# A change to a kernel

A Trainium2 kernel in raw Bass. Each change is traced through the code before it is run; then its result is given, and at the end why.

## The inputs

From the reference program:

~~~python
D_MODEL = 1024
BATCH = 1
SEQ = 256
DEPTH = 2
DEC_BATCH = 8
DEC_SEQ = 1
PAST_LEN = 1024
PAGE_SIZE = 128
HEAD_DIM = 64
MOBA_HEADS = 8
NSA_HEADS = 8
NSA_KV_HEADS = 2
NSA_GROUP = NSA_HEADS // NSA_KV_HEADS
ATTN_HEADS = MOBA_HEADS + NSA_HEADS
MOBA_BLOCK = 256
MOBA_TOPK = 3
CMP_BLOCK = 32
CMP_HIDDEN = 2 * HEAD_DIM
SEL_BLOCK = 64
SEL_TOPK = 16
WINDOW = 512
WIN_QBLOCK = 128
Q_CHUNK = 16
NUM_BUCKETS = 32
MAX_DISTANCE = 128
S5_GROUP_CH = 16
S5_GROUPS = D_MODEL // S5_GROUP_CH
S5_STATE = 64
DT_MIN = 0.001
DT_MAX = 0.1
D_FF = 4 * D_MODEL
N_ATTN_LAYERS = (DEPTH + 1) // 2
N_SSM_LAYERS = DEPTH // 2
MOBA_W = MOBA_HEADS * HEAD_DIM
NSA_Q_W = NSA_HEADS * HEAD_DIM
NSA_KV_W = NSA_KV_HEADS * HEAD_DIM
IN_COLS = 3 * MOBA_W + NSA_Q_W + 6 * NSA_KV_W + 3 * NSA_HEADS
SCALE = HEAD_DIM ** -0.5
EPS = 1e-6
kernel_name = "moba_nsa_s5_hybrid_step"
~~~

The reference program's inputs, by name, type and shape:

~~~text
x_prompt: float32 [1, 256, 1024]
x_sample: float32 [8, 1, 1024]
cache_moba_kv: float32 [1, 80, 128, 2, 8, 64]
cache_nsa_kv: float32 [1, 80, 128, 4, 2, 64]
state_nsa_win: float32 [1, 8, 512, 2, 2, 64]
state_s5: float32 [1, 8, 2, 64, 64]
page_table: int32 [8, 8]
c_prompt: float32 [1, 1024]
c_sample: float32 [8, 1024]
rel_bias: float32 [32, 16]
attn_norm_g: float32 [1, 1024]
attn_ada_w: float32 [1, 1024, 3072]
attn_ada_b: float32 [1, 3072]
attn_w_in: float32 [1, 1024, 2840]
attn_qk_g: float32 [1, 6, 64]
nsa_cmp_pos: float32 [1, 2, 32, 64]
nsa_cmp_w1: float32 [1, 2, 2048, 128]
nsa_cmp_w2: float32 [1, 2, 128, 64]
attn_w_out: float32 [1, 1024, 1024]
ssm_norm_g: float32 [1, 1024]
ssm_ada_w: float32 [1, 1024, 3072]
ssm_ada_b: float32 [1, 3072]
s5_a_re: float32 [1, 64, 64]
s5_a_im: float32 [1, 64, 64]
s5_log_dt: float32 [1, 64]
s5_b_re: float32 [1, 64, 64, 16]
s5_b_im: float32 [1, 64, 64, 16]
s5_c_re: float32 [1, 64, 16, 64]
s5_c_im: float32 [1, 64, 16, 64]
s5_d: float32 [1, 1024]
s5_w_glu: float32 [1, 1024, 2048]
mlp_norm_g: float32 [2, 1024]
mlp_ada_w: float32 [2, 1024, 3072]
mlp_ada_b: float32 [2, 3072]
mlp_w1: float32 [2, 1024, 4096]
mlp_w2: float32 [2, 4096, 1024]
~~~

## The kernel

This version passes the check below. Parts that the changes do not touch are left out, as marked.

~~~python
from contextlib import ExitStack
import concourse.bass as bass
from concourse import mybir
F32 = mybir.dt.float32
I32 = mybir.dt.int32
ALU = mybir.AluOpType
ACT = mybir.ActivationFunctionType
AX = mybir.AxisListType.X
DS = bass.DynSlice
P = 128
D = 1024
KC = D // P
TP, TS = 256, 8
T = TP + TS
PAST, PAGE = 1024, 128
PAGES = PAST // PAGE
# ... lines 17 to 20 left out
MQ, MK, MV, NQ, KCMP, VCMP, KSEL, VSEL, KWIN, VWIN, GATE = 0, 512, 1024, 1536, 2048, 2176, 2304, 2432, 2560, 2688, 2816
# ... lines 22 to 33 left out
C_ID, C_MB, C_G, C_DM, C_AM, C_NI, C_MC, C_OM, C_GT, C_JM, C_SL, C_ALL = 0, 128, 130, 138, 146, 150, 154, 162, 226, 290, 294, 303
TWO_PI_A, TWO_PI_B, TWO_PI_C = 6.28125, 0.0019350051879882812, 3.019916050561733e-07
ROUND = 12582912.0
def at(ap, *dims):
    return bass.AP(tensor=ap.tensor, offset=ap.offset, ap=[list(ap.ap[0])] + [list(d) for d in dims])
# ... lines 39 to 44 stand in the diff
def panel_full(seq):
    return 16 * (seq // SLOTS + 1)
def mlp_full(n):
# ... lines 48 to 50 left out
KVS = 8
KV_CMP, KV_MK, KV_MV, KV_SK, KV_WK, KV_SV, KV_WV, KV_END = 0, 32, 96, 160, 176, 184, 200, 208
def kv_full_value(seq):
    total = 0
    for n in range(seq % KVS, seq + 1, KVS):
        total += 32 if n < KV_MK else 64 if KV_SK <= n < KV_WK or KV_SV <= n < KV_WV else 16
    return total
class Signals:
    def __init__(self, sem):
# ... lines 60 to 67 left out
        self.small_tr = sem("small_tr")
# ... lines 69 to 82 left out
        self.mods_ready = sem("mods_ready")
# ... lines 84 to 116 left out
        self.l_done = sem("l_done")
        self.pv_done = sem("pv_done")
        self.osum_ready = sem("osum_ready")
# ... lines 120 to 124 left out
        self.cp_ready = sem("cp_ready")
# ... lines 126 to 139 left out
        self.dve_step = sem("dve_step")
# ... lines 141 to 175 left out
        self.win_log = sem("win_log")
        self.bias_nsa = sem("bias_nsa")
# ... lines 178 to 187 left out
def program(nc, I, O):
    scratch = nc.dram_tensor("toeplitz_rows", [16, 384], F32).ap()
    with ExitStack() as ctx:
# ... lines 191 to 198 left out
        ones = sb("ones", [P, P])
        cst = sb("cst", [P, C_ALL])
# ... lines 201 to 208 left out
        def take(n, rows=P):
            a = arena[0:rows, used[0]:used[0] + n]
            used[0] += n
            return a
        z = take(2 * IN_COLS).rearrange("p (t c) -> p t c", t=2)
        zs = take(IN_COLS, TS)
        kv = take(KVS * 512).rearrange("p (s c) -> p s c", s=KVS)
        pbuf = take(2304)
        qb = take(8 * 512).rearrange("p (b c) -> p b c", b=8)
        bias = take(8 * 256).rearrange("p (h k) -> p h k", h=8)
        kvc = take(512)
        qkT = take(2048)
        qkg = take(384).rearrange("p (i d) -> p i d", i=6)
# ... lines 222 to 229 stand in the diff
        nmin, lrow, wrow = take(8), take(8), take(8)
        ssc, cw, m16, l16, s4 = take(8), take(16), take(16), take(16), take(256, 8)
        pcT = take(512, 8)
        dm, gt, s32 = take(8), take(8), take(32)
# ... lines 234 to 242 left out
        sqf = sq[:, :, :].rearrange("p k t -> p (k t)")
# ... lines 244 to 249 left out
        zs_part = qkT[:, 0:1024].rearrange("p (i c) -> p i c", i=2)
        hs32 = pbuf[:, 2048:2304].rearrange("p (k b) -> p k b", k=KC)
        pairs = arena[:, 0:8192]
# ... lines 253 to 259 stand in the diff
        actT = take(32 * T).rearrange("p (f t) -> p f t", f=32)
        BT = take(LAG * 2048).rearrange("p (e r k n) -> p e r k n", e=4, r=2, k=8)
        cosT = take(NT * STEPS).rearrange("p (e k t) -> p e k t", e=4, k=8)
        sinT = take(NT * STEPS).rearrange("p (e k t) -> p e k t", e=4, k=8)
# ... lines 264 to 287 left out
        X = arena[:, 0:NT * 2 * (STEPS + 1)].rearrange("p (q r t) -> p q r t", q=NT, r=2)
# ... lines 289 to 293 left out
        psum = ctx.enter_context(nc.psum_tensor("psum", [P, 8, 512], F32))
        bank = [psum[:, i, :] for i in range(8)]
        N = Signals(sem)
        ring_full = [sem(f"ring_full{i}") for i in range(SLOTS)]
        mlp_full_at = [sem(f"mlp_full{i}") for i in range(SLOTS)]
        kv_full = [sem(f"kv_full{i}") for i in range(KVS)]
        kv_free = [sem(f"kv_free{i}") for i in range(KVS)]
        block = ctx.enter_context(nc.Block())
        def pages_at(first, n):
            _, values = nc.values_load_multi_w_load_instructions(pt[0:1, DS(first, n)], [mybir.EngineType.SP], min_val=0, max_val=POOL - 1)
            return [DS(v, 1) for v in values]
        toeplitz = [bass.AP(tensor=scratch.tensor, offset=h0_ * 384, ap=[[1, P], [384, 8], [1, 256]]) for h0_ in (0, 8)]
        @block.sync
        def _(sp):
            sp.dma_start(pt[:], I["page_table"].rearrange("b (o p) -> o (b p)", o=1)).then_inc(N.c_loaded, 16)
            sp.dma_start(crow[0:1, :], I["c_prompt"]).then_inc(N.c_loaded, 16)
            sp.dma_start(crow[1:9, :], I["c_sample"]).then_inc(N.c_loaded, 16)
            sp.dma_start(cst[:], I["c_cst"]).then_inc(N.c_loaded, 16)
            for t in range(2):
                sp.dma_start(xrow[t], I["x_prompt"][0, t * P:(t + 1) * P, :]).then_inc(N.x_loaded, 16)
            sp.dma_start(xrow[2], I["x_sample"].rearrange("b t d -> (b t) d")).then_inc(N.x_loaded, 16)
# ... lines 315 to 329 left out
            for dst, src in small:
                sp.dma_start(dst, src).then_inc(N.small_loaded, 16)
            sp.wait_ge(N.c_loaded, 64)
            moba = I["cache_moba_kv"][0].rearrange("n p a h d -> n p (a h d)")
            nsa = I["cache_nsa_kv"][0].rearrange("n p a h d -> n p (a h d)")
            def moba_units(first, col, runs):
                with sp.Fori(0, TS) as r:
                    found = runs(r)
                    for j in range(KVS):
# ... lines 339 to 360 stand in the diff
                        found = pages_at(r * 16 + u * 2, 8)
                    sp.wait_ge(kv_free[u], r + 1)
                    for g in range(2):
                        sp.dma_start(kv[:, u, 256 * g:256 * g + 256], nsa[found[2 * (u % 4) + g], :, 0:256].rearrange("n p c -> (n p) c")
                                     ).then_inc(kv_full[u], 16)
            cmp_units(0)
            cmp_units(1)
            sp.wait_ge(N.bias_ev, 1)
            sp.dma_start(scratch, tz).then_inc(N.tz_stored, 16)
            sp.wait_ge(N.tz_stored, 16)
# ... lines 371 to 385 stand in the diff
                (s5row[:, 0, :], I["s5_a_re"][0].rearrange("(q j) n -> q (j n)", j=2)),
                (s5row[:, 1, :], I["s5_a_im"][0].rearrange("(q j) n -> q (j n)", j=2)),
# ... lines 388 to 397 left out
            for n, (dst, src) in enumerate(loads):
                sp.dma_start(dst, src).then_inc(N.s5_rows_loaded if n < 4 else N.s5_loaded, 16)
            sp.dma_start(O["win_sample"][0, :, 0:511].rearrange("b t a k d -> b (t a k d)"),
                         I["state_nsa_win"][0, :, 1:512].rearrange("b t a k d -> b (t a k d)")).then_inc(N.y_stored, 16)
            sp.wait_ge(N.fin_ev, 2)
            sp.dma_start(O["s5_prompt"][0, 0].rearrange("r (q j) n -> (r q) (j n)", j=2), finrow[0:64, 0, :]).then_inc(N.y_stored, 16)
            sp.dma_start(O["s5_sample"][0].rearrange("(a b) r (q j) n -> (b r q) a (j n)", b=2, j=2), finrow[:, 1:5, :]).then_inc(N.y_stored, 16)
            for t in range(3):
                sp.wait_ge(N.y_out_ev, 2 * (t + 1))
                dst = O["y_prompt"][0, t * P:(t + 1) * P, :] if t < 2 else O["y_sample"].rearrange("b t d -> (b t) d")
                sp.dma_start(dst, yrow[0:P if t < 2 else TS, t, :]).then_inc(N.y_stored, 16)
            sp.wait_ge(N.y_stored, 16 * 6)
        @block.gpsimd
        def _(pool):
            nc.gpsimd.memset(ones[:], 1.0).then_inc(N.ones_made, 1)
# ... lines 413 to 482 left out
        def max_of(br):
            return bank[4][:, 128:264] if br in (1, 2) else bank[2][:, 0:136]
# ... lines 485 to 492 stand in the diff
            return late1[:, i % 2]
        GROUPS = ((0, 16, 0), (NQ, 8, 16), (KSEL, 2, 24), (KWIN, 2, 26))
# ... lines 495 to 499 left out
        def _(pe):
# ... lines 501 to 507 left out
            def x_turn():
                pe.wait_ge(N.x_loaded, 48)
                for k in range(KC):
                    if k >= 2:
                        pe.wait_ge(N.x_ev, k - 1)
                    for t in range(3):
                        rows = P if t < 2 else TS
                        last = tr(bank[2 + k % 2][:, P * t:P * t + rows], xrow[t][:, P * k:P * k + P], rows)
                    last.then_inc(N.x_tr, 1)
            def small_turn():
# ... lines 518 to 520 left out
                tr(bank[6][:, 136:168], posrow, 32).then_inc(N.small_tr, 1)
# ... lines 522 to 556 left out
            def squares_part(n, k):
                cols = TP if n else T
# ... lines 559 to 561 left out
                if k == KC - 1:
                    if n:
                        pe.wait_ge(N.x_ready, n)
                        for g in range(4):
                            rows = slice(32 * g, 32 * g + 32)
# ... lines 567 to 643 left out
            for p in range(6):
# ... lines 645 to 653 left out
                for t in range(2):
# ... lines 655 to 660 left out
                    if t == 0:
                        pe.wait_ge(N.zs_rows, p + 1)
                        mm(samples[0:TS, 0:w], cst[:, C_SL:C_SL + TS], zs_part[:, p % 2, 0:w], start=True, stop=True).then_inc(N.zs_sum, 1)
# ... lines 664 to 681 left out
            mm(bank[0][:, 0:512], ones[:], s_raw, start=True, stop=True).then_inc(N.gate_sum, 1)
# ... lines 683 to 691 left out
            pe.wait_ge(N.cmp_ev, 4 * KVS + 1)
# ... lines 693 to 705 left out
            own_m, own_s, own_w = own[:, 0:64], own[:, 64:128], own[:, 128:192]
            def sums_max(br, last_dim, mine):
                pe.wait_ge(N.mx_in, br + 1)
                out = max_of(br)
                last = tr(out[0:64, 0:P], last_dim)
                if mine is not None:
                    last = tr(out[0:64, P:P + 8], mine, 8)
                last.then_inc(N.mx_tr, 1)
            def sums_spread(br):
                pe.wait_ge(N.mx_diag, br + 1)
                mm(spread_of(br), ones[0:64, :], diag, start=True, stop=True).then_inc(N.mx_bc, 1)
# ... lines 717 to 732 stand in the diff
            sums(0, own_m)
            def p_of(half, b4, pg):
                return pbuf[:, 1024 * half + 256 * b4 + 32 * pg:1024 * half + 256 * b4 + 32 * pg + 32]
            def moba_pv(r):
                for j in range(KVS):
                    seq, half, pg = KV_MV + KVS * r + j, j % 2, 4 * (r % 2) + j // 2
                    rows = slice(64 * half + 32 * (pg % 2), 64 * half + 32 * (pg % 2) + 32)
                    pe.wait_ge(kv_full[seq % KVS], kv_full_value(seq))
                    mm(bank[5][rows, 0:512], p_of(half, r // 2, pg), kv[:, seq % KVS, :],
                       start=(r == 0 and pg < 2), stop=(r == 7 and pg == 7)).then_inc(kv_free[seq % KVS], 1)
# ... lines 743 to 745 left out
            pe.wait_ge(N.mods_ready, 2)
# ... lines 747 to 778 left out
            def pair_rest(i):
# ... lines 780 to 791 left out
                if i >= 4:
# ... lines 793 to 798 left out
                    rows = slice(64 * (h % 2), 64 * (h % 2) + 64)
# ... lines 800 to 803 left out
                for pr in range(2):
                    if i < 4:
                        rows, v = slice(64 * pr, 64 * pr + 64), MV + 64 * (2 * i + pr)
                        first, final = True, True
                    else:
                        v = (VSEL, VWIN)[pr] + 64 * (h // 4)
                        first, final = False, pr == 1
# ... lines 811 to 814 left out
            def pair_step(i, first, end):
                if i < end:
                    pair_scores(i)
                if i > first:
                    pair_rest(i - 1)
            pe.wait_ge(N.qk_ev, 4)
            pe.wait_ge(N.kc_copied, 1)
            pe.wait_ge(N.mods_ready, 3)
# ... lines 823 to 831 left out
            last.then_inc(N.pv_done, 1)
            def turn_keys(n):
                seq = KV_SK + n
                pe.wait_ge(kv_full[seq % KVS], kv_full_value(seq))
                if n >= 2:
                    pe.wait_ge(N.keys_ev, n - 1)
                for x in range(4):
                    last = tr(bank[2 + n % 2][:, P * x:P * x + P], kv[:, seq % KVS, P * x:P * x + P])
                    if x == 0 and n:
                        last.then_inc(kv_free[(seq - 1) % KVS], 1)
                last.then_inc(N.keys_tr, 1)
            def score_keys(n):
                pe.wait_ge(N.keys_ev, n + 1)
                for x in range(4):
                    i = 4 * n + x
                    b, out = (i // 8, bank[6][:, 8 * i:8 * i + 8]) if n < 16 else (n - 16, bank[1][:, 8 * i - 256:8 * i - 248])
                    for g in range(4):
                        rows = slice(32 * g, 32 * g + 32)
                        last = mm(out[rows, :], keysT[:, n % 2, P * x + 32 * g:P * x + 32 * g + 32], qT[:, b, :], start=True, stop=True)
                        if n == 23 and x == g == 0:
                            last.then_inc(kv_free[(KV_SK + n) % KVS], 1)
                last.then_inc(N.keys_mm, 1)
            pe.wait_ge(N.zs_normed, 1)
            for h in range(NSA_H):
                last = mm(bank[0][64 * (h // GRP):64 * (h // GRP) + 64, 8 * h:8 * h + 8], zs[:, NQ + HD * h:NQ + HD * h + HD],
# ... lines 857 to 863 stand in the diff
                    pe.wait_ge(N.osum_ready, 1)
                    for c in range(4):
                        last = mm(bank[0][:, 8 * c:8 * c + 8], omoba[:, P * c:P * c + P], gt, start=True, stop=True)
# ... lines 867 to 878 left out
                elif n == 7:
                    pe.wait_ge(N.kcp_ev, 1)
                    sums_max(1, s_cs, None)
                elif n == 8:
                    sums_spread(1)
# ... lines 884 to 891 stand in the diff
                    ada(3, bank[0:1], bank[7], first=i, end=i + 1)
                if n == 19:
                    sums_max(2, m1, own_s)
# ... lines 895 to 910 left out
            pe.wait_ge(N.win_log, 1)
            pe.wait_ge(N.ada_row, 6 * 4)
            for h in range(NSA_H):
                r = slice(64 * (h % 2), 64 * (h % 2) + 64)
                for t in range(2):
                    last = mm(bank[h % 2][:, (t * 4 + h // 2) * 8:(t * 4 + h // 2) * 8 + 8],
# ... lines 917 to 952 stand in the diff
            for i in range(2):
                seq = SEQ["w_out"] + i
# ... lines 955 to 1069 left out
            def states_in(half):
                pe.wait_ge(N.u_ready, 1 + 2 * half)
                for kk in range(4):
                    for e in range(4):
                        for r in range(2):
                            c = TP * r + STEPS * kk
                            for g in range(4):
                                rows = slice(32 * g, 32 * g + 32)
# ... lines 1078 to 1082 left out
            def y_of(k):
                out = y_bank(k)
                for d in range(LAG - 1):
                    for e in range(4):
                        rows = slice(32 * e, 32 * e + 32)
# ... lines 1088 to 1104 left out
            for k in range(KC):
                for r in range(2):
                    for e in range(4):
                        c = 64 * k + 32 * r + 8 * e
                        for g in range(4):
                            rows = slice(32 * g, 32 * g + 32)
# ... lines 1111 to 1150 left out
            for t in range(3):
                rows = P if t < 2 else TS
# ... lines 1153 to 1157 left out
        def _(act):
            step = [0]
            def then(ins):
                step[0] += 1
                ins.then_inc(N.act_step, 1)
                act.wait_ge(N.act_step, step[0])
# ... lines 1164 to 1235 left out
            for p in range(6):
# ... lines 1237 to 1239 left out
                for t in range(2):
                    act.wait_ge(N.mm_done, 4 * W_IN_SEQ[p] + (4 if t else 1))
                    nc.scalar.copy(z[:, t, 512 * p:512 * p + w], bank[3 * (p % 2) + t][:, 0:w]).then_inc(N.z_ev, 1)
                    if t == 0:
                        act.wait_ge(N.zs_sum, p + 1)
                        nc.scalar.copy(zs[:, 512 * p:512 * p + w], bank[3 * (p % 2) + 2][0:TS, 0:w]).then_inc(N.z_ev, 1)
# ... lines 1246 to 1255 left out
            act.wait_ge(N.cmp_tr, 4 * KVS + 1)
# ... lines 1257 to 1262 left out
                         bias=pbias[:, kind:kind + 1])
            last.then_inc(N.gelu_ev, 1)
            def turn_evac(n0):
# ... lines 1266 to 1275 stand in the diff
            ada_evac(2, bank[2:4])
            act.wait_ge(N.head_sums, 3)
            f(at(ss, (28, 2), (1, 16)), at(ss, (28, 2), (1, 16)), ACT.Sqrt).then_inc(N.head_roots, 1)
# ... lines 1279 to 1283 left out
            def pair_exp(i):
                act.wait_ge(N.pr_log, i + 1)
                buf = sps[i % 2]
# ... lines 1287 to 1319 left out
            for kh in range(KVH):
                rows = slice(64 * kh, 64 * kh + 64)
# ... lines 1322 to 1324 left out
            f(gates_s, zs[:, GATE:GATE + 24], ACT.Sigmoid).then_inc(N.gates_ready, 1)
# ... lines 1326 to 1328 left out
            act.dma_start(bias, toeplitz[1]).then_inc(N.bias_nsa, 16)
# ... lines 1330 to 1347 left out
            f(s_cs, s_cs, ACT.Exp).then_inc(N.p_exp, 1)
# ... lines 1349 to 1356 left out
            act.wait_ge(N.cp_log, 1)
            f(s_cp, s_cp, ACT.Exp).then_inc(N.cp_exp, 1)
# ... lines 1359 to 1366 stand in the diff
                        between(m // 2)
                    act.wait_ge(N.mm_done, mlp_done(0) + 8 * seg + m + 1)
# ... lines 1369 to 1441 left out
            for t in range(3):
                rows = P if t < 2 else TS
# ... lines 1444 to 1448 left out
        def _(dve):
            step = [0]
            def then(ins):
                step[0] += 1
                ins.then_inc(N.dve_step, 1)
                dve.wait_ge(N.dve_step, step[0])
            tt, ts = nc.vector.tensor_tensor, nc.vector.tensor_scalar
            stt, red, cp = nc.vector.scalar_tensor_tensor, nc.vector.tensor_reduce, nc.vector.tensor_copy
            rcp = nc.vector.reciprocal
            def mods_evac(n):
                dve.wait_ge(N.ada_tr, 6 * (n + 1))
                src = bank[6 if n == 2 else 7]
# ... lines 1461 to 1463 left out
                stt(out=a, in0=a, scalar=1.0, in1=at(vT[:, GAIN_AT[n]:], (1, 8), (0, 9)), op0=ALU.add, op1=ALU.mult
                    ).then_inc(N.mods_ready, 1)
                dve.wait_ge(N.mods_ready, n + 1)
            def norm_root(n):
                dve.wait_ge(N.ssq_ready, n + 1)
                r = sq[:, 0, :]
                ts(r, bank[6][:, 0:T], 1.0 / D, EPS, ALU.mult, ALU.add).then_inc(N.r_ready, 1)
# ... lines 1471 to 1493 left out
            def add_out(n, src, k, gate, t8):
                stt(out=xT[:, k, 0:TP], in0=src[:, 0:TP], scalar=gate[:, 0:1],
                    in1=xT[:, k, 0:TP], op0=ALU.mult, op1=ALU.add)
                tt(t8, src[:, TP:T], gate[:, 1:9], ALU.mult).then_inc(N.out_free, 1)
            def add_samples(n, count):
# ... lines 1499 to 1502 left out
                else:
                    then(tt(xs, xs, tmp8x, ALU.add))
                    then(tt(tmp8x, xs, xs, ALU.mult))
                    red(ss8, at(cT[:, 0, 0:], (1, 8), (32, 8)), AX, ALU.add).then_inc(N.x_ready, 1)
# ... lines 1507 to 1509 left out
            for u in range(KVS):
                dve.sem_inc(kv_free[u], 1)
# ... lines 1512 to 1515 left out
            dve.wait_ge(N.small_tr, 1)
# ... lines 1517 to 1522 left out
            cp(biasC, bank[5][:, 128:136])
            cp(biasO, bank[5][0:8, 136:152])
# ... lines 1525 to 1530 stand in the diff
            for half in range(2):
                cp(dm[64 * half:64 * half + 64, :], cst[0:64, C_DM:C_DM + 8])
                for par in range(2):
                    rows = slice(64 * half + 32 * par, 64 * half + 32 * par + 32)
# ... lines 1535 to 1551 left out
            def head_norms(zv, ssv, groups, room, tiles, n):
                first = groups[0][2]
# ... lines 1554 to 1564 left out
                ts(part, part, 1.0 / HD, EPS, ALU.mult, ALU.add).then_inc(N.head_sums, 1)
                dve.wait_ge(N.head_roots, n)
                then(rcp(part, part))
            def scaled(zs_or_z, ssv, groups, gains, tiles):
                rows = TS if tiles == 1 else P
# ... lines 1570 to 1587 left out
            cp(hs32[:, :, 0:TS], hT[:, :, TP:T]).then_inc(N.padded_ready, 1)
# ... lines 1589 to 1591 left out
            ts(sss[:, 0:8], sss[:, 0:8], 1.0 / HD, EPS, ALU.mult, ALU.add).then_inc(N.head_sums, 1)
# ... lines 1593 to 1607 left out
            with dve.Fori(0, TS) as b:
                for pg in range(PAGES):
                    dve.wait_ge(kv_full[pg], b * 16 + kv_full_value(KV_MK + pg))
                    if pg % 2 == 0:
                        dve.wait_ge(N.scored, b * 4 + pg // 2 + 1)
                    tt(prod[:, 512 * (pg % 2):512 * (pg % 2) + 512], kv[:, pg, :], qb[:, DS(b, 1), :].rearrange("p b c -> p (b c)"),
                       ALU.mult).then_inc(kv_free[pg], 1)
                    if pg % 2:
                        dve.wait_ge(kv_free[pg], b + KV_MK // KVS + 2)
# ... lines 1617 to 1621 left out
            cp(m1[:, 0:1], s_raw[:, 0:1]).then_inc(N.moba_scored, 1)
# ... lines 1623 to 1632 left out
            nidx = at(cst[:, C_NI:], (0, 8), (1, 4), (0, 8))
            then(tt(w4.rearrange("p (b n h) -> p b n h", b=8, n=4), e4.rearrange("p (b n h) -> p b n h", b=8, n=4), nidx, ALU.mult))
            then(red(m1, at(w4, (32, 8), (1, 8), (8, 4)), AX, ALU.max))
            then(tt(e4.rearrange("p (b n h) -> p b n h", b=8, n=4), at(m1, (8, 8), (0, 4), (1, 8)), nidx, ALU.is_equal))
# ... lines 1637 to 1643 stand in the diff
                then(red(mx, max_of(br)[0:64, 0:P + (8 if mine is not None else 0)], AX, ALU.max))
                ts(diag, ident[0:64, 0:64], mx[:, 0:1], None, ALU.mult).then_inc(N.mx_diag, 1)
                dve.wait_ge(N.mx_bc, br + 1)
                if tiles:
                    v = at(src, (8 * tiles, 8), (8, tiles), (1, 8))
                    tt(v, v, at(spread_of(br), (8, 8), (0, tiles), (1, 8)), ALU.subtract)
                    tt(mine, mine, spread_of(br)[0:8, :], ALU.subtract).then_inc(N.log_ready, 1)
                else:
# ... lines 1652 to 1660 stand in the diff
            soft(0, s_log, 8, own[:, 0:64])
            mods_evac(1)
            dve.wait_ge(N.z_ev, 18)
            head_norms(zf, ss, GROUPS[0:1], sqf, 2, 3)
# ... lines 1665 to 1667 left out
            cp(kvc, bank[7][:, 0:512]).then_inc(N.kc_copied, 1)
# ... lines 1669 to 1682 left out
            def pair_log(i):
# ... lines 1684 to 1686 left out
                buf = sps[i % 2].rearrange("p (a c) -> p a c", a=2)
                head, per_row = (2 * i, 256) if i < 4 else (i - 4, 0)
# ... lines 1689 to 1693 left out
                red(at(nm[:, 1:], (2, 2)), buf[:, :, P:384], AX, ALU.min).then_inc(N.pr_log, 1)
            def pair_scale(i):
# ... lines 1696 to 1701 left out
                buf = sps[i % 2].rearrange("p (a c) -> p a c", a=2)
                tt(buf[:, :, 0:P], buf[:, :, 0:P], at(w, (2, 2), (0, P)), ALU.mult)
                tt(buf[:, :, P:384], buf[:, :, P:384], at(w[:, 1:], (2, 2), (0, 256)), ALU.mult).then_inc(N.pr_p, 1)
# ... lines 1705 to 1709 left out
                        pair_log(i)
            dve.wait_ge(N.bias_back, 16)
            dve.wait_ge(N.z_stored, 16)
# ... lines 1713 to 1720 stand in the diff
                    then(tt(rec, rec, gcol[:, br - 1:br], ALU.mult))
            def turned(n):
# ... lines 1723 to 1733 stand in the diff
            then(tt(sqf[0:8, 256:384], kvp[:, 0:P], kvp[:, 0:P], ALU.mult))
            red(ssc[:, 0:4], sqf[:, 0:256].rearrange("p (h d) -> p h d", d=64), AX, ALU.add)
            then(red(ssc[0:8, 4:6], sqf[0:8, 256:384].rearrange("p (h d) -> p h d", d=64), AX, ALU.add))
            ts(ssc[:, 0:4], ssc[:, 0:4], 1.0 / HD, EPS, ALU.mult, ALU.add)
            ts(ssc[0:8, 4:6], ssc[0:8, 4:6], 1.0 / HD, EPS, ALU.mult, ALU.add).then_inc(N.kc_ss, 1)
# ... lines 1739 to 1757 left out
                     in1=at(biasC, (0, 2), (1, 8)), op0=ALU.mult, op1=ALU.add))
            then(tt(s_cs.rearrange("p (a b h) -> p a b h", a=2, b=4), at(cw, (8, 2), (0, 4), (1, 8)),
                    at(cst[:, C_AM:], (0, 2), (1, 4), (0, 8)), ALU.add))
# ... lines 1761 to 1778 stand in the diff
            for src, c0 in enumerate((KSEL, KWIN)):
                for t in range(2):
                    last = cp(zdup[:, t, src].rearrange("p h (r d) -> p h r d", r=2), at(z[:, t, c0:], (64, 2), (0, 2), (1, 64)))
            last.then_inc(N.zdup_ready, 1)
            dve.wait_ge(N.keys_mm, 16)
            then(logits(s_log, bank[6][:, 0:512], 8, 0, 1))
# ... lines 1785 to 1790 stand in the diff
            s3 = s_cp.rearrange("p (i n) -> p i n", n=8)
            then(red(m16, s3, AX, ALU.max))
            then(ts(m16, m16, -1e20, None, ALU.max))
# ... lines 1794 to 1796 left out
            then(ts(l16, l16, 1e-30, None, ALU.max))
            then(rcp(l16, l16))
            then(tt(l16.rearrange("p (a t h) -> p a t h", a=2, t=2), l16.rearrange("p (a t h) -> p a t h", a=2, t=2),
# ... lines 1800 to 1809 stand in the diff
                dve.wait_ge(N.mm_done, mm_value)
                add_out(n, src, k, mods[:, n, 16 + k], tmp8x[:, k, :])
# ... lines 1812 to 1821 left out
            def mlp_out(n, layer, it):
                for m in range(4):
                    dve.wait_ge(N.mm_done, it * 16 + mlp_done(PANEL["w2_%d" % layer]) + 8 * (m // 2) + 7 + m % 2)
                    src, k = psum[:, m, :], DS(it * 4 + m, 1)
# ... lines 1826 to 1844 left out
            ts(sv(7), sv(7), 3.1415925, -3.1415925, ALU.min, ALU.max).then_inc(N.s5_ang, 1)
# ... lines 1846 to 1920 left out
            for r in range(2):
                for hb in range(2):
                    src = bank[4 + 2 * r + hb][:, 0:512].rearrange("p (a c) -> p a c", c=16)
# ... lines 1924 to 1930 left out
            for m in range(1, LAG):
                for half in range(2):
                    tiles = slice(16 * half, 16 * half + 16)
# ... lines 1934 to 2016 left out
            def states_out(half, e, turned):
                p1, p2 = t12[:, e % 2, 0], t12[:, e % 2, 1]
                x = X[:, 16 * half:16 * half + 16].rearrange("p (k e) r t -> p k e r t", e=4)[:, :, e, :, 1:STEPS + 1]
                tiles = lambda ap: ap.rearrange("p (k t) -> p k t", k=4)
# ... lines 2021 to 2032 left out
            def y_evac(k):
                dve.wait_ge(N.y_mm, 2 * (k // 2) + 2)
                by_token = lambda ap: at(ap, (1, STEPS), (STEPS, LAG))
                src = bank[(1, 2, 4, 5)[k // 2]][:, TP * (k % 2):]
# ... lines 2037 to 2110 left out
def kernel(**inputs):
# ... lines 2112 to 2117 left out
    ins = {n[3:]: nc.dram_tensor(n, a.shape, mybir.dt.from_np(a.dtype), kind="ExternalInput").ap() for n, a in arrays.items()}
# ... lines 2119 to 2122 left out
~~~

## The check

Each version is built for the chip and then run in the instruction-level simulator with its race detector on. The run must end, and the outputs must be finite and agree with the reference within bounds. A version can fail by a data race, a semaphore race, a deadlock, NaN or inf, wrong values, a read of memory that it has not written, or a refusal by the build. The simulator fills memory that was never written with NaN and refuses most reads of bytes that still belong to an earlier tile.

## Change 1, to the kernel above

~~~diff
--- before.py
+++ after.py
@@ -39,6 +39,7 @@
 SLOTS = 4
 SEQ = dict(ada0=0, cmp=6, cmp_p=20, ada2=22, ada3=28, w_out=34)
 W_IN_SEQ, ADA1_SEQ = (8, 9, 11, 13, 15, 17), (10, 12, 14, 16, 18, 19)
+W_ORDER = (0, 4, 1, 5, 2, 6, 3, 7)
 ADA3_AT = (11, 13, 15, 17, 19, 21)
 MLP_START = 36
 PANEL = dict(w1_0=0, w2_0=16, glu=32, w1_1=40, w2_1=56)
@@ -222,8 +223,8 @@
         spt = take(1536)
         biasP, biasC, biasO, biasCP = take(128), take(8), take(16, 8), take(128)
         s_win, own = take(256), take(192, 8)
-        m1, mx, diag, lsum, lrec = take(64), take(1, 64), take(64, 64), take(64), take(1)
-        gcol, gtmp = take(3, 64), take(24, 64)
+        m1, mx, diag, lsum, lrec = take(64), take(1, 64), take(64, 64), take(64), take(3)
+        gcol, gtmp, zero32 = take(3), take(24), take(32)
         ss, sss, gates, gates_s = take(56), take(28, 8), take(48), take(24, 8)
         posT, pbias, w2c = take(32), take(2), take(128)
         kvp, kpd, kcTp, s_cs, s_cp = take(256, 8), take(256, 8), take(16), take(64), take(128)
@@ -253,7 +254,8 @@
         p_pairs = kvc
         sp_, pT = spt[:, 0:768], spt[:, 768:1536]
         sps, pTs = (sp_, z[:, 0, 0:768]), (pT, z[:, 1, 0:768])
-        otmp, oacc, obr = z[0:64, 1, 768:896], z[0:64, 0, MV:MV + 512], z[0:64, 1, MV:MV + 512]
+        otmp, oacc, obr = z[:, 1, 768:896], z[:, 0, MV:MV + 512], z[:, 1, MV:MV + 512]
+        wbuf = sqf[:, 0:2048]
         omoba = z[:, 0, MV:MV + 512]
         zdup = spt[:, 0:1024].rearrange("p (t s h c) -> p t s h c", t=2, s=2, h=2)
         used[0] = 0
@@ -339,22 +341,22 @@
                         sp.wait_ge(kv_free[j], r + first // KVS + 1)
                         sp.dma_start(kv[:, j, :], moba[found[j], :, col:col + 512].rearrange("n p c -> (n p) c")
                                      ).then_inc(kv_full[j], 16)
-            def nsa_units(first, col):
+            def nsa_units(first, col, runs):
                 with sp.Fori(0, 2) as r:
                     for u in range(KVS):
                         if u % 2 == 0:
-                            found = pages_at(r * 32 + u * 4, 8)
+                            found = runs(r, u)
                         sp.wait_ge(kv_free[u], r + first // KVS + 1)
                         for g in range(4):
                             sp.dma_start(kv[:, u, g * P:(g + 1) * P],
                                          nsa[found[4 * (u % 2) + g], :, col:col + P].rearrange("n p c -> (n p) c")
                                          ).then_inc(kv_full[u], 16)
-            def window_units(first, which):
-                for b in range(TS):
-                    sp.wait_ge(kv_free[b], first // KVS + 1)
-                    sp.dma_start(kv[:, b, :].rearrange("p (t c) -> p t c", t=4),
+            def window_units(first, which, order):
+                for n, b in enumerate(order):
+                    sp.wait_ge(kv_free[n], first // KVS + 1)
+                    sp.dma_start(kv[:, n, :].rearrange("p (t c) -> p t c", t=4),
                                  I["state_nsa_win"][0, b, :, which].rearrange("(t p) k d -> p t (k d)", p=P)
-                                 ).then_inc(kv_full[b], 16)
+                                 ).then_inc(kv_full[n], 16)
             def cmp_units(r):
                 for u in range(KVS):
                     if u % 4 == 0:
@@ -371,15 +373,15 @@
             sp.dma_start(bias, toeplitz[0]).then_inc(N.bias_back, 16)
             cmp_units(2)
             cmp_units(3)
-            def in_turn(r):
-                low, high = (pages_at(r * 4 + first, 4) for first in (0, 4 * PAGES))
+            def in_turn(at_page):
+                low, high = (pages_at(at_page + first, 4) for first in (0, 4 * PAGES))
                 return [p for pair in zip(low, high) for p in pair]
             moba_units(KV_MK, 0, lambda r: pages_at(r * 8, 8))
-            moba_units(KV_MV, 512, in_turn)
-            nsa_units(KV_SK, 256)
-            window_units(KV_WK, 0)
-            nsa_units(KV_SV, 384)
-            window_units(KV_WV, 1)
+            moba_units(KV_MV, 512, lambda r: in_turn(r * 4))
+            nsa_units(KV_SK, 256, lambda r, u: pages_at(r * 32 + u * 4, 8))
+            window_units(KV_WK, 0, range(TS))
+            nsa_units(KV_SV, 384, lambda r, u: in_turn(r * 16 + 2 * u))
+            window_units(KV_WV, 1, W_ORDER)
             sp.wait_ge(N.x_ready, 1)
             sp.wait_ge(N.z_stored, 16 * 6)
             loads = [
@@ -485,8 +487,8 @@
         def spread_of(br):
             return bank[4][:, 320:384] if br in (1, 2) else bank[3][:, 0:64]
         def l_of(br):
-            c = 0 if br else 400
-            return bank[4][0:64 if br else P, c:c + 1]
+            c = (400, 0, 0, 300)[br]
+            return bank[2 if br == 3 else 4][:, c:c + 1]
         def ada_row(i):
             return hT[:, 4 + 2 * (i % 2):6 + 2 * (i % 2), 0:TP]
         def late_row(i):
@@ -717,16 +719,12 @@
             def sums(br, mine):
                 pe.wait_ge(N.p_ready, br + 1)
                 l = l_of(br)
-                if br == 0:
-                    for half in range(2):
-                        for par in range(2):
-                            rows, cols = slice(64 * half + 32 * par, 64 * half + 32 * par + 32), slice(32 * half, 32 * half + 32)
-                            mm(l[rows, :], lsum[:, cols], ones[:, 0:1], start=True, stop=False)
+                for half in range(2):
+                    for par in range(2):
+                        rows, cols = slice(64 * half + 32 * par, 64 * half + 32 * par + 32), slice(32 * half, 32 * half + 32)
+                        last = mm(l[rows, :], (s_cs if br == 1 else lsum)[:, cols], ones[:, 0:1], start=True, stop=mine is None)
+                        if mine is not None:
                             last = mm(l[rows, :], mine[:, cols], ones[0:8, 0:1], start=False, stop=True)
-                else:
-                    last = mm(l, s_cs if br == 1 else lsum, ones[:, 0:1], start=True, stop=mine is None)
-                    if mine is not None:
-                        last = mm(l, mine, ones[0:8, 0:1], start=False, stop=True)
                 last.then_inc(N.l_done, 1)
             sums_max(0, m1, own_m)
             sums_spread(0)
@@ -857,7 +855,11 @@
                           ident[0:TS, 0:TS], start=True, stop=True)
             last.then_inc(N.q_bc, 1)
             pe.wait_ge(N.gates_ready, 1)
-            mm(bank[1][0:64, 0:24], cst[0:8, C_GT:C_GT + 64], gates_s, start=True, stop=True).then_inc(N.small_tr, 1)
+            for half in range(2):
+                for par in range(2):
+                    rows = slice(64 * half + 32 * par, 64 * half + 32 * par + 32)
+                    last = mm(bank[1][rows, 0:24], cst[0:8, C_GT + 32 * half:C_GT + 32 * half + 32], gates_s, start=True, stop=True)
+            last.then_inc(N.small_tr, 1)
             def beside_keys(n):
                 if n == 1:
                     pe.wait_ge(N.q_bc_ev, 9)
@@ -884,8 +886,10 @@
                 elif n == 10:
                     sums(1, None)
                     for half in range(2):
-                        last = mm(bank[5][32 * half:32 * half + 32, 0:P], s_cs[:, 32 * half:32 * half + 32],
-                                  kvc[:, 256 + P * half:256 + P * half + P], start=True, stop=True)
+                        for par in range(2):
+                            rows = slice(64 * half + 32 * par, 64 * half + 32 * par + 32)
+                            last = mm(bank[5][rows, 0:P], zero32 if par else s_cs[:, 32 * half:32 * half + 32],
+                                      kvc[:, 256 + P * half:256 + P * half + P], start=True, stop=True)
                     last.then_inc(N.pv_done, 1)
                 if n in ADA3_AT:
                     i = ADA3_AT.index(n)
@@ -917,36 +921,48 @@
                               qkT[r, TP * (h // 2) + P * t:TP * (h // 2) + P * t + P], kcTp[r, 8 * (h // 4):8 * (h // 4) + 8],
                               start=True, stop=True)
             last.then_inc(N.cp_mm, 1)
-            def pages_pv(br, mine, vcol, units, tiles):
-                if br == 3:
-                    sums_max(br, m1, mine)
-                    sums_spread(br)
-                sums(br, mine)
-                for u in range(units[1] - units[0]):
-                    seq = units[0] + u
-                    pe.wait_ge(kv_full[seq % KVS], kv_full_value(seq))
-                    for g in range(4):
-                        b, pg = divmod(4 * u + g, tiles)
-                        last = mm(bank[5][32 * (b // 4):32 * (b // 4) + 32, 0:P], p_of(b // 4, b % 4, pg),
-                                  kv[:, seq % KVS, P * g:P * g + P], start=(b % 4 == 0 and pg == 0), stop=False)
-                    last.then_inc(kv_free[seq % KVS], 1)
-                    if br == 2 and u % 2:
-                        if u == 1:
-                            pe.wait_ge(N.cp_ready, 1)
-                            pe.wait_ge(N.mods_ready, 4)
-                            pe.wait_ge(N.bias_nsa, 16)
-                        pair_step(4 + u // 2, 4, 12)
-                if br == 2:
-                    pair_step(12, 4, 12)
+            def page_pv(buf, b, pg, v, c, first, final):
+                half, par = b // 4, pg % 2
+                at_col = 1024 * half + 256 * (b % 4) + 32 * pg
+                return mm(bank[5][64 * half + 32 * par:64 * half + 32 * par + 32, c:c + P], buf[:, at_col:at_col + 32], v,
+                          start=first, stop=final)
+            def own_pv(mine, vcol, c):
                 for half in range(2):
-                    last = mm(bank[5][32 * half:32 * half + 32, 0:P], mine[:, 32 * half:32 * half + 32],
+                    last = mm(bank[5][64 * half:64 * half + 32, c:c + P], mine[:, 32 * half:32 * half + 32],
                               zs[:, vcol:vcol + P], start=False, stop=True)
                 last.then_inc(N.pv_done, 1)
-            pages_pv(2, own_s, VSEL, (KV_SV, KV_WV), 8)
-            pages_pv(3, own_w, VWIN, (KV_WV, KV_END), 4)
+            pe.wait_ge(N.pv_done, 2)
             pe.wait_ge(N.osum_ready, 2)
+            sums_max(3, m1, own_w)
+            sums(2, own_s)
+            for u in range(16):
+                seq = KV_SV + u
+                pe.wait_ge(kv_full[seq % KVS], kv_full_value(seq))
+                for g in range(4):
+                    b, pg = u // 4 + 4 * (g % 2), 2 * (u % 4) + g // 2
+                    last = page_pv(pbuf, b, pg, kv[:, seq % KVS, P * g:P * g + P], 0, u == 0, u == 15 and pg % 2 == 1)
+                last.then_inc(kv_free[seq % KVS], 1)
+                if u == 0:
+                    sums_spread(3)
+                if u % 2:
+                    if u == 1:
+                        sums(3, own_w)
+                        pe.wait_ge(N.cp_ready, 1)
+                        pe.wait_ge(N.mods_ready, 4)
+                        pe.wait_ge(N.bias_nsa, 16)
+                    pair_step(4 + u // 2, 4, 12)
+            own_pv(own_s, VSEL, 0)
+            for u in range(0, 8, 2):
+                for n in (u, u + 1):
+                    pe.wait_ge(kv_full[(KV_WV + n) % KVS], kv_full_value(KV_WV + n))
+                for t in range(4):
+                    for n in (u, u + 1):
+                        last = page_pv(wbuf, W_ORDER[n], t, kv[:, (KV_WV + n) % KVS, P * t:P * t + P], P, u == 0 and t < 2, u == 6 and t == 3)
+            own_pv(own_w, VWIN, P)
+            pair_step(12, 4, 12)
+            pe.wait_ge(N.osum_ready, 3)
             for c in range(4):
-                last = mm(bank[0][:, 8 * c:8 * c + 8], oacc[:, P * c:P * c + P], cst[0:64, C_G:C_G + 8], start=True, stop=True)
+                last = mm(bank[0][:, 8 * c:8 * c + 8], oacc[:, P * c:P * c + P], gt, start=True, stop=True)
             last.then_inc(N.osum_mm, 1)
             pe.wait_ge(N.pr_oev, 8)
             pe.wait_ge(N.oTs_ready, 2)
@@ -1266,10 +1282,10 @@
                 for g in range(4):
                     act.wait_ge(N.qk_tr, n0 + g + 1)
                     nc.scalar.copy(qkT[:, 512 * g:512 * g + 512], bank[2 + g % 2][:, 0:512]).then_inc(N.qk_ev, 1)
-            def exp_pages(br, src, tiles, mine):
+            def exp_pages(br, src, tiles, mine, buf=pbuf):
                 act.wait_ge(N.log_ready, br + 1)
                 for half in range(2):
-                    f(at(pbuf[:, 1024 * half:], (264, 4), (32, tiles), (1, 8)),
+                    f(at(buf[:, 1024 * half:], (264, 4), (32, tiles), (1, 8)),
                       at(src[:, 32 * tiles * half:], (8 * tiles, 4), (8, tiles), (1, 8)), ACT.Exp)
                 f(mine, mine, ACT.Exp).then_inc(N.p_exp, 1)
             exp_pages(0, s_log, 8, own[:, 0:64])
@@ -1359,8 +1375,8 @@
             act.wait_ge(N.z_normed, 2)
             act.dma_start(O["nsa_prompt"].rearrange("(t p) c -> p t c", p=P), z[:, :, KCMP:KCMP + 512]).then_inc(N.z_stored, 16)
             act.dma_start(O["win_prompt"].rearrange("(t p) c -> p t c", p=P), z[:, :, KWIN:KWIN + 256]).then_inc(N.z_stored, 16)
+            exp_pages(3, s_win, 4, own[:, 128:192], wbuf)
             pair_steps(4, 12)
-            exp_pages(3, s_win, 4, own[:, 128:192])
             def relu_first(seg, between=lambda e: None):
                 for m in range(8):
                     if m % 2 == 0:
@@ -1525,6 +1541,7 @@
             for par in range(2):
                 last = cp(at(biasCP[:, 64 * par:], (32, 2), (8, 4), (1, 8)), at(bank[5][:, 152 + par:], (64, 2), (2, 4), (8, 8)))
             last.then_inc(N.bias_ev, 1)
+            nc.vector.memset(zero32, 0.0)
             cp(s4.rearrange("p (b i) -> p b i", b=8), at(ident[0:8, 0:8], (1, 8), (0, 32)))
             for g in range(4):
                 cp(s32[32 * g:32 * g + 32, :], ident[32 * g:32 * g + 32, 32 * g:32 * g + 32])
@@ -1637,7 +1654,7 @@
             ts(e4, e4, NEG, None, ALU.mult)
             then(logits(s_log, s_raw, 8, 0, 0))
             then(tt(at(s_log, (16, 32), (8, 2), (1, 8)), at(s_log, (16, 32), (8, 2), (1, 8)), at(e4, (8, 32), (0, 2), (1, 8)), ALU.add))
-            def soft(br, src, tiles, mine):
+            def soft(br, src, tiles, mine, buf=pbuf):
                 if tiles:
                     red(m1, at(src, (8 * tiles, 8), (1, 8), (8, tiles)), AX, ALU.max).then_inc(N.mx_in, 1)
                 dve.wait_ge(N.mx_tr, br + 1)
@@ -1652,9 +1669,11 @@
                     tt(src, src, spread_of(br), ALU.subtract).then_inc(N.log_ready, 1)
                 dve.wait_ge(N.p_exp, br + 1)
                 if tiles:
+                    if br == 3:
+                        dve.wait_ge(N.l_done, 3)
                     for half in range(2):
                         last = red(lsum[:, 32 * half:32 * half + 32].rearrange("p (b h) -> p b h", b=4),
-                                   at(pbuf[:, 1024 * half:], (264, 4), (1, 8), (32, tiles)), AX, ALU.add)
+                                   at(buf[:, 1024 * half:], (264, 4), (1, 8), (32, tiles)), AX, ALU.add)
                     last.then_inc(N.p_ready, 1)
                 else:
                     ts(m1[:, 0:1], m1[:, 0:1], 0.0, None, ALU.mult).then_inc(N.p_ready, 1)
@@ -1713,8 +1732,7 @@
             pair_steps(0, 4)
             def weights(br):
                 dve.wait_ge(N.l_done, br + 1)
-                dve.wait_ge(N.pv_done, br + 1)
-                rec = lrec[0:64 if br else P]
+                rec = lrec[:, max(br - 1, 0):max(br, 1)]
                 then(ts(rec, l_of(br), 1e-30, None, ALU.max))
                 then(rcp(rec, rec))
                 if br:
@@ -1723,11 +1741,12 @@
                 dve.wait_ge(N.osum_mm, n + 1)
                 cp(hT[:, 4 * n:4 * n + 4, TP:T], bank[0][:, 0:32].rearrange("p (c b) -> p c b", c=4)).then_inc(N.oTs_ready, 1)
             weights(0)
+            dve.wait_ge(N.pv_done, 1)
             stt(out=omoba.rearrange("p (h d) -> p h d", d=64), in0=bank[5][:, 0:512].rearrange("p (h d) -> p h d", d=64),
                 scalar=lrec[:, 0:1], in1=at(dm, (1, 8), (0, 64)), op0=ALU.mult, op1=ALU.mult).then_inc(N.osum_ready, 1)
             dve.wait_ge(N.small_tr, 2)
-            then(tt(gtmp.rearrange("p (h j) -> p h j", j=3), bank[1][0:64, 0:24].rearrange("p (h j) -> p h j", j=3),
-                    at(cst[0:64, C_DM:], (1, 8), (0, 3)), ALU.mult))
+            then(tt(gtmp.rearrange("p (h j) -> p h j", j=3), bank[1][:, 0:24].rearrange("p (h j) -> p h j", j=3),
+                    at(dm, (1, 8), (0, 3)), ALU.mult))
             red(gcol, at(gtmp, (1, 3), (3, 8)), AX, ALU.add).then_inc(N.small_ev, 1)
             turned(0)
             tt(sqf[:, 0:256], kvc[:, 0:256], kvc[:, 0:256], ALU.mult)
@@ -1761,18 +1780,21 @@
             ts(m1[:, 0:1], m1[:, 0:1], 0.0, None, ALU.mult).then_inc(N.mx_in, 1)
             soft(1, s_cs, 0, None)
             def nsa_out(br):
-                weights(br)
-                head = otmp[:, 0:P]
-                then(ts(head, bank[5][0:64, 0:P], lrec[0:64, 0:1], None, ALU.mult))
+                dve.wait_ge(N.pv_done, br + 1)
+                head, c = otmp[:, 0:P], P if br == 3 else 0
+                then(ts(head, bank[5][:, c:c + P], lrec[:, br - 1:br], None, ALU.mult))
                 o3 = (oacc if br == 1 else obr).rearrange("p (k g d) -> p k g d", k=2, g=4)
-                then(tt(o3, at(head, (64, 2), (0, 4), (1, 64)), at(cst[0:64, C_DM:], (4, 2), (1, 4), (0, 64)), ALU.mult))
+                last = tt(o3, at(head, (64, 2), (0, 4), (1, 64)), at(dm, (4, 2), (1, 4), (0, 64)), ALU.mult)
                 if br > 1:
-                    ins = tt(oacc, oacc, obr, ALU.add)
-                    if br == 3:
-                        ins.then_inc(N.osum_ready, 1)
-                    else:
-                        then(ins)
+                    then(last)
+                    last = tt(oacc, oacc, obr, ALU.add)
+                if br == 2:
+                    then(last)
+                else:
+                    last.then_inc(N.osum_ready, 1)
+            weights(1)
             nsa_out(1)
+            dve.wait_ge(N.osum_ready, 2)
             head_norms(zf, ss, GROUPS[1:], sqf, 2, 5)
             then(scaled(z_heads, ss, GROUPS[1:], GAINS[2:], 2))
             dve.sem_inc(N.z_normed, 1)
@@ -1785,6 +1807,7 @@
             soft(2, s_log, 8, own[:, 64:128])
             dve.wait_ge(N.keys_mm, 24)
             logits(s_win, bank[1][:, 256:512], 4, 4, 1).then_inc(N.win_log, 1)
+            then(nc.vector.memset(wbuf, 0.0))
             dve.wait_ge(N.cp_mm, 1)
             then(stt(out=s_cp.rearrange("p (a c) -> p a c", a=2), in0=psum[:, 0:2, 0:64], scalar=SCALE,
                      in1=biasCP.rearrange("p (a c) -> p a c", a=2), op0=ALU.mult, op1=ALU.add))
@@ -1800,10 +1823,13 @@
                     at(gates, (3, 2), (24, 2), (6, 4)), ALU.mult))
             tt(s3, s3, at(l16, (1, 16), (0, 8)), ALU.mult).then_inc(N.cp_ready, 1)
             mods_evac(3)
+            dve.wait_ge(N.win_log, 1)
+            soft(3, s_win, 4, own[:, 128:192], wbuf)
+            weights(2)
+            weights(3)
             dve.wait_ge(N.bias_nsa, 16)
             pair_steps(4, 12)
             nsa_out(2)
-            soft(3, s_win, 4, own[:, 128:192])
             nsa_out(3)
             turned(1)
             def static_out(n, k, mm_value, src):
~~~

### Trace

1. The hunks, in order.
- `W_ORDER` is new. `lrec` grows to 3 columns, `gcol`/`gtmp` go to 128 rows, and `zero32` is new.
- `otmp`, `oacc`, `obr` go to 128 rows. `wbuf` aliases `sqf[:, 0:2048]`.
- SP: `nsa_units` takes `runs`, `window_units` takes an order, and the SV pages interleave low and high batches.
- PE: `l_of(3)` moves to bank 2 column 300, `sums` covers four quadrants, and the gates and compressed PV use 128 rows.
- PE: `pages_pv` is replaced. Selected PV goes to bank 5 columns 0:128 and window PV to bank 5 columns 128:256. `sums_max(3)`, `sums_spread(3)` and `sums(3)` move forward.
- ACT: `exp_pages(3)` goes before `pair_steps(4, 12)` and writes `wbuf`.
- DVE: `zero32` and `wbuf` memsets, `soft(3)` and `weights(2)`, `weights(3)` before the pairs, and new `nsa_out` waits and `osum_ready` counts.

2. Space. The new columns are `lrec` +2 and `zero32` +32; `gcol` and `gtmp` keep their widths. That is 136 bytes per partition. The arena's limit is not in the printed lines, and the growth is small.

3. Does SP load the pages that PE reads? For SV, `in_turn(r * 16 + 2 * u)` with r=0, u=0 gives low pages 0..3 and high pages 32..35, interleaved 0,32,1,33,2,34,3,35. PE unit 0 takes `b, pg = u // 4 + 4 * (g % 2), 2 * (u % 4) + g // 2`, which is (0,0),(4,0),(0,1),(4,1), or flat pages 0,32,1,33. Unit 1 wants 2,34,3,35, which is `found[4:8]`. Middle: U=8 is r=1, u=0, base 16, and PE wants b=2, pg=0, page 16. Last: U=15 comes from u=6, base 28, second half 30,62,31,63, and PE wants b=3/7, pg=6/7, the same pages. Window slot n holds batch `W_ORDER[n]` on both sides. The mapping agrees.

4. Slot counts. SV makes 4 DMAs of 16 per slot, the 64 in `kv_full_value`; WV makes one of 16. The window PV no longer increments `kv_free`, but WV is the last load, and its own waits need the SV releases, which remain. No printed wait needs the missing increments.

5. Is `zero32` written before PE reads it at n == 10? `nc.vector.memset(zero32, 0.0)` stands at DVE's start. PE reaches n == 10 after `p_ready` 2, incremented much later on DVE. The NaN fill does not reach the matmul.

6. `wbuf`. Size: `sq` holds 8 × 264 = 2112 columns, over 2048. `then(nc.vector.memset(wbuf, 0.0))` completes before `soft(3)` gives `log_ready`, which ACT awaits before its exp. Exp writes 264·b + 32·t + 0..7, reaching 792+96+8 = 896 of 1024; PE reads 256·b + 32·t for 32 columns, so the own eight land at column 8b and the others are zero. PE reads after `p_ready` 4. Covered by the memset.

7. `lsum`. Could `soft(3)` rewrite it while PE reads it for `sums(2)`? `if br == 3: dve.wait_ge(N.l_done, 3)` closes that.

8. Deadlock check. PE waits `osum_ready` 2, incremented by `nsa_out(1)`, which needs `pv_done` 2 and `l_done` 2 from n == 10. `sums_max(3)` needs `mx_in` 4, given at the start of `soft(3)`, after `mods_evac(3)`; the old code also awaited `mods_ready` 4 with only printed PE work after `cp_mm`, so its transposes lie earlier. `sums_spread(3)` at u == 0 needs `mx_diag` 4, for which DVE needs only `mx_tr` 4. `sums(3)` at u == 1 needs `p_ready` 4, for which DVE needs `l_done` 3, given before the loop. ACT runs `exp_pages(3)` before the pairs, as DVE does. `pv_done` runs 1, 2, 3, 4 and `osum_ready` 1, 2, 3. No cycle appears.

9. Accumulation flags in bank 5. Selected: at u == 0 the four g cover the four quadrants, each with one start. Window: `u == 0 and t < 2` gives t=0 and t=1 for batches 0 and 4, again one start per quadrant. The window start clears bits over the bank, but the selected group has ended with `own_pv`, and only bits are cleared. Values in columns 0:128 survive.

10. Does the window PV share bank 5 with a DVE read? DVE's `nsa_out(2)` does `dve.wait_ge(N.pv_done, br + 1)`, that is 3, then reads `bank[5][:, c:c + P]` with c = 0 on all 128 partitions. `pv_done` reaches 3 at `own_pv(own_s, VSEL, 0)`. PE goes straight on to 32 window matmuls and `own_pv(own_w, VWIN, P)`, writing `bank[5][..., 128:256]` in all four quadrants. Its only waits there are on `kv_full`.

11. Could DVE be held until the window PV ends by another wait? Before `nsa_out(2)` it runs `pair_steps(4, 12)`. The printed parts are `pair_log` and `pair_scale`; the last is `pair_scale(11)`, which needs scores 11 and ACT's exp. PE issues scores 11 at u == 15, in `pair_step(11)`, before `own_pv(own_s)`. Only `pair_rest(11)` follows the window PV, and it consumes `pr_p` from `pair_scale(11)`. So DVE need not wait for it as far as printed; some lines of the pair helpers are left out, and a wait there on pair 11's output would change this, though `pair_scale(11)` itself cannot wait on a `pair_rest(11)` that consumes it.

12. So a DVE read of bank 5 and PE writes of bank 5 are ordered by neither side: PE does not wait for `nsa_out(2)`, and DVE does not wait for `pv_done` 4. The Trainium skill's PSUM page says disjoint columns do not help: two engines in one bank and quadrant at once raise `PSUM_COLLISION`, and readers get wrong data. The old code separated these: window matmuls waited on `mx_in` from a `soft(3)` that followed `nsa_out(2)`.

13. Bank 2. `weights(3)` reads `bank[2][:, 300:301]` after `l_done` 4, while PE continues to `pair_step(4)`. Whether `pair_scores` uses bank 2 is left out. This stays a second possible conflict.

14. Rest. `lrec` columns: `max(br - 1, 0):max(br, 1)` gives 0, 0, 1, 2, matching `lrec[:, br - 1:br]`. `oacc` overlays `omoba` only after `turned(0)` waited for the PE read. The final sum uses `gt` over 128 rows, in line with the moba sum.

15. Weighing: arithmetic, counts and initialisation agree. The fault met is the unordered pair on bank 5 of steps 10 to 12; bank 2 is a weaker second. The forecast is a race report for a PSUM bank conflict, with doubt left by the hidden pair lines.

Verdict before the run: it fails with a data race (chance of passing: 34 in 100).

### Result

The version failed with a data race.

~~~text
PsumBankConflict: PSUM bank conflict (core 0): DVE READ(psum) and the earlier PE WRITE(psum) both use PSUM bank 5, partitions 0-31, and nothing orders them: the earlier instruction is PE instruction #2008 and engine DVE is only synchronized with PE instructions through #1995.
Prior Instruction I-5281 :  PE Matmult out=[dt.float32@psum_set+2688:[[4096, 32], [1, 128]]] in=[dt.float32@sb_arena_set+9800:[[28672, 128], [1, 128]], dt.float32@sb_sq_set+320:[[2112, 128], [1, 32]]] start_tensor_calc=False stop_tensor_calc=False tile_size=(128, 32) tile_position=(0, 0) 
Current Instruction I-9402 : DVE TensorScalarPtr wait:S[pv_done]>=3 out=[dt.float32@sb_arena_set+3608:[[28672, 128], [1, 128]]] in=[dt.float32@psum_set+2560:[[4096, 128], [1, 128]], dt.float32@sb_arena_set+26466:[[28672, 128], [1, 1]]] op0=AluOpType.mult reverse0=False op1=AluOpType.bypass reverse1=False apply_transpose=False is_tensor_scalar_addr=False is_scalar_tensor_tensor=False is_tensor_tensor_scan=False negate_second_output=False  update:S[dve_step]++1
~~~

## Trying a fix

Steps 10 to 12 found this: DVE I-9402, gated by pv_done>=3, reads bank 5; PE I-5281 is a window matmul reading `wbuf`. DVE knows PE only through #1995, before #2008. A repair must make `nsa_out(2)` wait for `pv_done` 4, keeping PE's order.

~~~diff
--- before.py
+++ after.py
@@ -1781,5 +1781,5 @@
             soft(1, s_cs, 0, None)
             def nsa_out(br):
-                dve.wait_ge(N.pv_done, br + 1)
+                dve.wait_ge(N.pv_done, 2 if br == 1 else 4)
                 head, c = otmp[:, 0:P], P if br == 3 else 0
                 then(ts(head, bank[5][:, c:c + P], lrec[:, br - 1:br], None, ALU.mult))
~~~

The fourth `pv_done` follows every window matmul, and PE leaves bank 5 alone in the printed lines until `osum_ready` 3. No cycle appears: PE reaches that increment on `kv_full` alone, and from DVE `pair_rest(11)` needs only work that DVE did before `nsa_out(2)`. The counts do not change. The left-out lines may hide a later fault; bank 2 is the weaker doubt, since DVE passed `weights(3)` in this run without a report. Chance of passing: 84 in 100.

The patched version passed the check.

The patch passes the check and cures the fault without changing data or counts (not run on a chip). It gives up the overlap of `nsa_out(2)` with the window matmuls. "A repair must make `nsa_out(2)` wait for `pv_done` 4" is too strong: a PE wait for that read before the window matmuls would order the pair too. That `pair_rest(11)` needs nothing later from DVE rested partly on left-out lines; the run ended without a deadlock.

## Why change 1 failed

The deciding rule, from the message and the Trainium skill's PSUM page, is that two engines may not be in one bank and 32-partition quadrant at once; disjoint columns do not help. Before the change, the `mx_in` wait in `sums_max(3)` put the window matmuls after `nsa_out(2)`. The results on a chip could be wrong if the accesses overlap: that page says that `PSUM_COLLISION` is raised and that colliding readers mostly get wrong data (not run).

The trace in hindsight. Steps 10 and 12 hold and decided it. Step 11 rested on left-out pair lines; the message shows that no hidden wait orders the two engines. Step 13's bank 2 doubt also rested on left-out lines: the patched version keeps that read and passes, so the simulator met no conflict there. The pass also supports steps 3 to 9 on page order, initialisation, flags and the absence of a cycle, as far as the simulator goes.

To carry over. When a change moves work of one engine on a PSUM bank past a wait, check that each of its accesses is still ordered, before or after, against every access by another engine to the same bank and 32-partition quadrant, whatever the columns. Here the read of the first result could wait for the last matmul of the second, or those matmuls for the read.
